# A change to a kernel

A Trainium2 kernel in raw Bass. Each change is traced through the code before it is run; then its result is given, and at the end why.

## The inputs

From the reference program:

~~~python
D_MODEL = 1024
BATCH = 1
SEQ = 256
DEPTH = 2
N_A_LAYERS = DEPTH // 2
N_B_LAYERS = DEPTH - N_A_LAYERS
Q_BLOCK = 128
NEG_INF = -1e30
NORM_EPS = 1e-6
NSA_HEADS = 16
NSA_GROUPS = 4
NSA_HPG = NSA_HEADS // NSA_GROUPS
NSA_DH = 64
CMP_BLOCK = 32
CMP_STRIDE = 16
CMP_HIDDEN = 256
SLC_BLOCK = 64
SLC_TOP = 16
WINDOW = 512
FORCE_SCORE = 1e4
NSA_IN_WIDTH = NSA_HEADS * NSA_DH + 6 * NSA_GROUPS * NSA_DH + 3 * NSA_HEADS
MLA_HEADS = 8
QK_NOPE = 128
QK_ROPE = 64
MLA_V = 128
Q_LORA = 384
KV_LORA = 256
ROPE_THETA = 10000.0
FFN_HIDDEN = -(-8 * D_MODEL // (3 * 256)) * 256
_gather_bg = jax.vmap(jax.vmap(lambda src, idx: src[idx]))
N_MIXERS = 2
D_FF = 2816
CONV_WIDTH = 31
N_HEADS = 8
HEAD_DIM = 64
QK_WIDTH = N_HEADS * 2 * HEAD_DIM
V_WIDTH = N_HEADS * 2 * HEAD_DIM
RMS_EPS = 1e-6
SUBLN_EPS = 1e-5
LN_EPS = 1e-5
N_CONV_LAYERS = (DEPTH + 1) // 2
N_ATTN_LAYERS = DEPTH // 2
_drawn_inputs = setup_inputs
def setup_inputs(seed=0):
    out = dict(first_inputs(seed))
    for name, value in second_inputs(seed + 1).items():
        if name != "x":
            out[name + "_2"] = value
    return out
def setup_inputs(seed=0):
    import zlib
    import numpy as np
    out = dict(_drawn_inputs(seed))
    spreads = {}
    factors = {'a_attn_norm': 3.271,
     'a_q_norm': 7.081,
     'a_kcmp_norm': 8.0,
     'a_kslc_norm': 8.0,
     'a_kwin_norm': 8.0,
     'a_cmp_pos_k': 8.0,
     'a_cmp_pos_v': 4.598,
     'a_cmp_k_b1': 8.0,
     'a_cmp_v_b1': 8.0,
     'kv_norm': 7.716,
     'kv_c_norm': 7.987,
     'kv_k_norm': 8.0,
     'b_attn_norm': 8.0,
     'b_q_a_norm': 8.0,
     'b_q_norm': 8.0,
     'conv_b_pw1_2': 21.299,
     'conv_ln_b_2': 22.686,
     'attn_lambda_q1_2': 30.94,
     'attn_subln_g_2': 21.968,
     'ffn_norm_pre_2': 6.706,
     'ffn_norm_post_2': 8.0,
     'mix_norm_pre_2': 4.996,
     'mix_norm_post_2': 6.871,
     'conv_b_dw_2': 8.0,
     'conv_ln_g_2': 8.0,
     'conv_b_pw2_2': 8.0,
     'attn_lambda_q2_2': 8.0,
     'attn_lambda_k2_2': 8.0}
    for name, (base, spread) in spreads.items():
        noise = np.random.default_rng([zlib.crc32(name.encode()), seed]).standard_normal(out[name].shape)
        drawn = base * np.exp(spread * noise) if base else spread * noise
        out[name] = jnp.asarray(drawn.astype(out[name].dtype))
    for name, factor in factors.items():
        out[name] = (out[name] * factor).astype(out[name].dtype)
    return out
~~~

## The kernel

This version passes the check below. Parts that the changes do not touch are left out, as marked.

~~~python
from contextlib import ExitStack
import numpy as np
import concourse.bass as bass
from concourse import mybir
ALU = mybir.AluOpType
ACT = mybir.ActivationFunctionType
F32 = mybir.dt.float32
F32R = mybir.dt.float32r
AX = mybir.AxisListType.X
P = 128
T = 256
NT = T // P
D = 1024
DC = D // P
EPS = 1e-6
LN_EPS = 1e-5
# ... lines 17 to 37 left out
AHEAD = 5
BEHIND = 3
H3 = 8
# ... lines 41 to 46 stand in the diff
U_QKV, U_WO, U_F6, U_END = 141, 149, 152, 174
UNITS = U_END + 2
COLS = [("attn_norm", 8), ("kv_norm", 8), ("b_attn_norm", 8), ("ffn_norm", 16), ("ffn_pre", 32),
# ... lines 50 to 57 left out
NCOLS = _at
# ... lines 59 to 61 left out
for _n, _w in (("ident", 128), ("ones", 128), ("causal", 512), ("mask", 512), ("dist", 512),
# ... lines 63 to 94 left out
        before = max([last.get(b, -1) for row in banks for b in row])
# ... lines 96 to 143 left out
def build(nc, stream, cols_d, rows_d, wide_d, taps_d, x_d, const_d, out_d):
    ctx = ExitStack()
    with ctx:
        def sb(name, shape, dt=F32):
            return ctx.enter_context(nc.sbuf_tensor(name, shape, dt))
        def sem(name):
            return ctx.enter_context(nc.semaphore(name))
        raw = sb("raw", [P, 2, UNIT])
        whi = sb("whi", [P, 2, UNIT], F32R)
        wlo = sb("wlo", [P, 2, UNIT], F32R)
        x = sb("x", [P, NT, D])
        xn = sb("xn", [P, NT, D])
        hthi = sb("hthi", [P, DC, T], F32R)
        htlo = sb("htlo", [P, DC, T], F32R)
# ... lines 158 to 160 left out
        hidhi = sb("hidhi", [P, 2, T], F32R)
        hidlo = sb("hidlo", [P, 2, T], F32R)
        wide = sb("wide", [P, 2, D])
        cols = sb("cols", [P, NCOLS])
# ... lines 165 to 176 left out
        lam = sb("lam", [P, 8])
# ... lines 178 to 180 left out
        bank = [ctx.enter_context(nc.psum_tensor(f"bank{i}", [P, 512], F32)) for i in range(8)]
        acc, tp, gub = bank[0:4], bank[4:6], bank[6:8]
        spare_banks = {RD[name] + 2 + j: (gub if name in INTO_GUB else acc)[j] for name in INTO_GUB + INTO_ACC for j in range(2)}
        def round_bank(r):
            return spare_banks.get(r, tp[r % 2])
        ident = const[:, KO["ident"]:KO["ident"] + P]
        ones = const[:, KO["ones"]:KO["ones"] + P]
        def col(name, i=0):
            return cols[:, CO[name] + i:CO[name] + i + 1]
# ... lines 190 to 196 left out
        conv_c = proj[:, 2304:4352].rearrange("p (c n) -> p c n", c=8)
        conv_s = proj[:, 4352:6400].rearrange("p (c n) -> p c n", c=8)
        conv_r = proj[:, 6400:6912].rearrange("p (c n) -> p c n", c=2)
        tap_w = {c: (tr[:, 2048 + 1024 * (c - BY_DVE):3072 + 1024 * (c - BY_DVE)] if c < 7 else att[:, 0:1024])
                 .rearrange("p (g q n) -> p g q n", g=STACK, q=SHIFTS) for c in range(BY_DVE, 8)}
        stacked = [v.rearrange("p (g n) -> p g n", g=STACK) for v in (
# ... lines 203 to 209 stand in the diff
        sq1 = att[:, 0:NT * 24 * 64].rearrange("p (t n) -> p t n", t=NT)
        blk = tr[:, 6144:6144 + 1920]
        kd = tr[:, 6144:8192].rearrange("p (t g d n) -> p t g d n", t=NT, g=8, d=2)
# ... lines 213 to 221 left out
        blkhi = hthi[:, :, :].rearrange("p c n -> p (c n)")[:, 0:1920]
        blklo = htlo[:, :, :].rearrange("p c n -> p (c n)")[:, 0:1920]
# ... lines 224 to 234 left out
        junk = [proj[:, 2304 + i * PITCH:2304 + (i + 1) * PITCH] for i in range(6)]
# ... lines 236 to 238 left out
        gate_up_bank = [b[:, :].rearrange("p (h n) -> p h n", h=2) for b in gub]
        s_sc = att[:, 0:1024].rearrange("p (i b n) -> p i b n", i=2, b=2)
        s_pr = att[:, 1024:2048].rearrange("p (i b n) -> p i b n", i=2, b=2)
# ... lines 242 to 247 stand in the diff
        s_hia, s_hib = sem("hi_a_done"), sem("hi_b_done")
        s_loa, s_lob = sem("lo_a_done"), sem("lo_b_done")
        s_usea, s_useb = sem("piece_a_used"), sem("piece_b_used")
        s_act, s_dve = sem("act_own"), sem("dve_own")
        s_x = sem("x_updated")
        s_std, s_rs = sem("std_done"), sem("rstd_done")
        s_gu, s_cgu = sem("gate_up_scaled"), sem("pw1_scaled")
        s_fin = sem("ffn_bank_finished")
        s_tr = sem("transposed")
        s_tf = [sem("transpose_bank_taken_0"), sem("transpose_bank_taken_1")]
        s_thi = sem("operand_hi_done")
        s_eva, s_evd = sem("step_taken_by_act"), sem("step_taken_by_dve")
        s_silu, s_hf, s_hh, s_hid = sem("silu_done"), sem("hidden_full"), sem("hidden_hi"), sem("hidden_done")
        s_fg = sem("gained_output_ready")
        s_half = sem("first_tile_done")
        s_sco, s_bia, s_exp, s_prob = sem("scores_done"), sem("scores_biased"), sem("exp_done"), sem("probs_done")
        s_pv = sem("values_summed")
        s_oh, s_ol, s_od = sem("output_hi_done"), sem("output_lo_done"), sem("output_taken")
        s_pss, s_phs = sem("post_square_summed"), sem("post_halves_added")
        s_pw, s_sig, s_glu = sem("pw1_gate_done"), sem("sigmoid_done"), sem("glu_done")
        s_out = sem("stored")
        s_tap, s_gtd = sem("tap_weights_loaded"), sem("gated_stored")
        s_stk = [sem(f"stacked_{i}") for i in range(SLOTS)]
        s_dw, s_cc = sem("chunk_convolved"), sem("chunk_biased")
        ev = {name: sem(name) for name in (
            "blk_ready", "sq1_ready", "ss1_ready", "qn_ready", "kd_ready",
            "hx_ready", "vz_ready", "gelu_in", "gelu_sig", "gelu_ready", "w2_done", "kcd_ready",
# ... lines 275 to 281 stand in the diff
        def pw1_ready(eng, u, m, c):
            if m == 0:
                eng.wait_ge(s_pw, sum(1 for w in PW1 for mm, q in enumerate(w) if mm == 0 and q % 2 and q <= 2 * c + 1))
            elif m == 1:
                eng.wait_ge(s_usea, u + 1)
            else:
                eng.wait_ge(s_useb, u + 1)
# ... lines 289 to 297 stand in the diff
            sp.dma_start(const[:, P:], const_d[:, P:NKEEP]).then_inc(s_ldk, 16)
            sp.dma_start(rows[:, :], rows_d[0].partition_broadcast(P)).then_inc(s_ldr, 16)
            sp.dma_start(biasc, const_d[:, NKEEP:NCONST]).then_inc(s_ldbc, 16)
            with sp.Fori(1, UNITS // 2) as i:
                for j in range(2):
                    sp.wait_ge(s_loa, i * 2 + (j - 1))
                    sp.dma_start(raw[:, j, 0:UA], stream[i * 2 + j, :, 0:UA]).then_inc(s_lda[j], 16)
                    sp.wait_ge(s_lob, i * 2 + (j - 1))
                    sp.dma_start(raw[:, j, UA:UNIT], stream[i * 2 + j, :, UA:UNIT]).then_inc(s_ldb[j], 16)
            for j in range(2):
                sp.wait_ge(s_lda[j], 16 * (UNITS // 2))
                sp.wait_ge(s_ldb[j], 16 * (UNITS // 2))
            for j in range(2):
                sp.wait_ge(s_x, 4 * UPDATES - 2 + 2 * j)
                sl = slice(j * 512, (j + 1) * 512)
                sp.dma_start(out_d.rearrange("(t p) n -> p t n", p=P)[:, :, sl], x[:, :, sl]).then_inc(s_out, 16)
            sp.wait_ge(s_out, 32)
        @block.gpsimd
        def _(pool):
# ... lines 317 to 322 left out
            for n in range(7):
                if n == 0:
                    pool.wait_ge(ev["cm1"], 1)
                if n == 2:
                    pool.wait_ge(s_ol, 16)
                    pool.wait_ge(s_x, 12)
# ... lines 329 to 354 left out
        def _(act):
            n = dict(own=0, thi=0)
            def own(ins):
                n["own"] += 1
                ins.then_inc(s_act, 1)
                act.wait_ge(s_act, n["own"])
            def hi_a(u, i=0):
                s = u % 2
                act.wait_ge(s_lda[s], i * 16 + 16 * (u // 2 + 1))
                if u >= 2:
                    act.wait_ge(s_usea, i * 2 + (u - 1))
                nc.scalar.activation(whi[:, s, 0:UA], raw[:, s, 0:UA], ACT.Copy).then_inc(s_hia, 1)
            def hi_b(u, i=0):
                s = u % 2
                act.wait_ge(s_ldb[s], i * 16 + 16 * (u // 2 + 1))
                if u >= 2:
                    act.wait_ge(s_useb, i * 2 + (u - 1))
                nc.scalar.activation(whi[:, s, UA:UNIT], raw[:, s, UA:UNIT], ACT.Copy).then_inc(s_hib, 1)
# ... lines 373 to 387 left out
            def evict(u, dst, m):
# ... lines 389 to 391 left out
                for j, (c, w) in enumerate(STEPS[u][2]):
                    ins = nc.scalar.activation(dst(0, u, c, w), acc[banks[0][j]][:, 0:w], ACT.Copy, scale=rs[:, NORM:NORM + 1])
                ins.then_inc(s_eva, 1)
            def sqrt_table():
                nc.scalar.activation(lam[:, 6:7], ident[:, 0:1], ACT.Sqrt)
            def sqrt(name, cnt, dim, eps, at=0):
# ... lines 398 to 400 left out
                nc.scalar.activation(std[0:r, at:at + cnt], ss[0:r, at:at + cnt], ACT.Sqrt,
                                     scale=1.0 / dim, bias=eps).then_inc(s_std, 1)
            def norm(m):
# ... lines 404 to 421 stand in the diff
                                                   scale=1.0 if gain is None else gain)
                    ins.then_inc(s_thi, 1)
            def ffn(fi, m):
                f = FUNITS[fi]
# ... lines 426 to 431 stand in the diff
                    act.wait_ge(s_gu, i * 2 + (FC * fi + j + 1))
                    nc.scalar.activation(sg[:, j, :], gu[:, j, 0:T], ACT.Silu).then_inc(s_silu, 1)
# ... lines 434 to 467 left out
            def attention(kind, besides={}):
                base, cnt = ITEM0[kind], NITEM[kind]
                def post(i):
                    g = base + i
                    if kind == "nsa" and i % 4 == 3:
                        act.wait_ge(s_pv, g + 1)
                        nc.scalar.activation(hthi[:, i // 4, :], gub[(i // 4) % 2][:, 0:T], ACT.Copy).then_inc(s_oh, 1)
                    if kind == "mla":
                        act.wait_ge(s_pv, g + 1)
                        nc.scalar.activation(hthi[:, i, :], gub[i % 2][:, 0:T], ACT.Copy).then_inc(s_oh, 1)
# ... lines 478 to 488 left out
                for i in range(cnt + LAG):
# ... lines 490 to 492 left out
                    if i < cnt:
                        act.wait_ge(s_bia, g + 1)
                        act.wait_ge(s_tr, item_round(kind, i - 2) + 1 if i >= 2 else RD[kind])
                        for b in range(2):
                            nk = {"nsa": P * (i % 2 + 1), "mla": P * (b + 1), "diff": T}[kind]
                            ins = nc.scalar.activation(s_pr[:, g % 2, b, 0:nk], s_sc[:, g % 2, b, 0:nk], ACT.Exp,
                                                       scale=1.0 if kind == "nsa" else -1.0,
                                                       bias=nmax[:, g % 2, b:b + 1],
                                                       accum_out=lsum[:, g % 2, b:b + 1])
                        ins.then_inc(s_exp, 1)
                    if 1 <= i <= cnt:
# ... lines 504 to 506 left out
                        if g >= 2:
                            act.wait_ge(s_pv, g - 1)
# ... lines 509 to 518 stand in the diff
                    r = RD["kcvc"] + 1
                    act.wait_ge(s_tr, r + 1)
                    for b in range(2):
                        src = tp[r % 2][64 * b:64 * b + 64, :].rearrange("p (a n) -> p a n", a=2)
                        nc.scalar.activation(kc2[0:64, 1, :, b, :], src, ACT.Copy)
                        ins = nc.scalar.activation(kc2[64:128, 1, :, b, 0:T - 1], src[:, :, 1:T], ACT.Copy)
                    ins.then_inc(s_tf[r % 2], 1)
            hi_b(U_CMP)
            hi_a(U_CMP + 1)
            act.wait_ge(s_evd, plan[U_IN + 6][3])
            act.wait_ge(s_eva, plan[U_IN + 6][2])
# ... lines 530 to 546 left out
            for q in range(4):
                ins = nc.scalar.activation(att[:, q * GJ:(q + 1) * GJ], tp[r % 2][:, q * GJ:(q + 1) * GJ], ACT.Identity,
                                           bias=col("b1", q))
# ... lines 550 to 605 left out
            operand("op_bq", [(c, col("b_attn_norm", c)) for c in range(DC)], U_KVA + 1,
                    after_first=lambda: evict(U_KVA, lambda t, u, c, w: kva[:, t, c:c + w], 2))
# ... lines 608 to 664 left out
            for r in range(4):
                rr = RD["k2"] + r
                act.wait_ge(s_tr, rr + 1)
                nc.scalar.activation(kT2[:, 2 * r:2 * r + 2, :], tp[rr % 2][:, :].rearrange("p (a n) -> p a n", a=2),
                                     ACT.Copy, scale=col("knope")).then_inc(s_tf[rr % 2], 1)
            for r in range(2):
                rr = RD["kpe"] + r
                act.wait_ge(s_tr, rr + 1)
                nc.scalar.activation(kpT[:, 2 * r:2 * r + 2, :], tp[rr % 2][:, :].rearrange("p (a n) -> p a n", a=2),
                                     ACT.Copy).then_inc(s_tf[rr % 2], 1)
# ... lines 675 to 690 left out
            def biased(c):
                act.wait_ge(s_dw, c - BY_DVE + 1)
                nc.scalar.activation(conv_c[:, c, :], conv_bank[c], ACT.Identity, bias=col("b_dw", c)).then_inc(s_cc, 1)
            for w, chunks in enumerate(PW1):
                u = U_PW1 + w
                if w > 0:
                    hi_b(u)
                hi_a(u + 1)
                if w == 0:
                    norm(5)
                for q in chunks:
                    if q % 2:
                        c = q // 2
                        act.wait_ge(s_cgu, c + 1)
                        nc.scalar.activation(sg[:, c % 2, :], gu[:, c % 2, T:2 * T], ACT.Sigmoid,
                                             bias=col("b_pw1", 8 + c)).then_inc(s_sig, 1)
# ... lines 707 to 709 left out
                biased(c)
            for q in range(4):
                act.wait_ge(ev["centred"], q + 1)
# ... lines 713 to 720 stand in the diff
                for c in (2 * q, 2 * q + 1):
                    ins = nc.scalar.activation(conv_s[:, c, :], conv_c[:, c, :], ACT.Silu, scale=col("ln_g", c),
                                               bias=col("ln_b", c))
                own(ins)
                h = slice(2 * q, 2 * q + 2)
                nc.scalar.activation(hthi[:, h, :], conv_s[:, h, :], ACT.Copy).then_inc(ev["conv_hi"], 1)
            mixer_out(U_PW2)
            post_mixer(1)
            hi_b(U_F4)
            operand("op_f4", [(c, col("ffn_pre", 8 + c)) for c in range(DC)], U_F4)
            ffn(3, 6)
# ... lines 732 to 738 stand in the diff
            operand("op_qkv", [(c, col("mix_pre", 8 + c)) for c in range(DC)], U_QKV)
            def k3_copies(first):
                act.wait_ge(ev["kz_zeroed"], 2)
                for r in (first, first + 1):
                    rr = RD["k3"] + r
                    act.wait_ge(s_tr, rr + 1)
                    for m in range(2):
                        ins = nc.scalar.activation(
                            kz[m * 64:(m + 1) * 64, m, 2 * r:2 * r + 2, :],
                            tp[rr % 2][m * 64:(m + 1) * 64, :].rearrange("p (a n) -> p a n", a=2), ACT.Copy)
                    ins.then_inc(s_tf[rr % 2], 1)
            for u in range(U_QKV, U_QKV + 8):
                step(u, lambda t, u, c, w: p3[:, t, (u - U_QKV) * PITCH + c:(u - U_QKV) * PITCH + c + w], 8, u == U_QKV)
                if u == U_QKV + 1:
                    act.wait_ge(ev["lam_sum"], 1)
                    nc.scalar.activation(lam[:, 2:4], lam[:, 0:2], ACT.Exp).then_inc(ev["lam_exp"], 1)
# ... lines 755 to 767 left out
        def _(pe):
# ... lines 769 to 775 left out
            def busy(cnt, of=hthi, out=gub[1]):
                for _ in range(cnt):
                    nc.tensor.matmul(out[:, 0:T], of[:, 0, 0:P], of[:, 1, :], start=True, stop=True)
# ... lines 779 to 788 left out
            def operand(name, src, nchunks):
                rounds(name, (nchunks + 1) // 2, P,
                       lambda q: [(P, P, src(t, 2 * q + j)) for j in range(min(2, nchunks - 2 * q)) for t in range(NT)])
# ... lines 792 to 806 left out
            def operand_in_two(name, src, there, spare=(0, 0)):
# ... lines 808 to 820 left out
                busy(spare[0], hidhi)
                one(0)
                one(1)
                busy(spare[1], hidhi)
                return hi_ready, all_turned, lo_ready
            def x_operand_in_two(name, m):
                def there(q):
# ... lines 828 to 834 stand in the diff
                def there(q):
# ... lines 836 to 842 stand in the diff
                r = RD[name]
                pe.wait_ge(s_rs, RSTD[f"n{m}"] + 1)
                bank_free(r)
                for t in range(NT):
                    ins = nc.tensor.matmul(tp[r % 2][:, t * P:(t + 1) * P],
                                           rs[:, NORM + t:NORM + t + 1].to_broadcast([P, P]), ident, start=True, stop=True)
# ... lines 849 to 853 left out
            def step(u, k0=0, ready=None):
# ... lines 855 to 860 left out
                pe.wait_ge(s_loa, u + 1)
                used_a = b_ready = False
                for k in range(kk):
# ... lines 864 to 868 left out
                    for t in range(NT):
                        for j, (c, w) in enumerate(pieces):
                            sl = slice(k * pitch + c, k * pitch + c + w)
                            lhs = slice(t * P, (t + 1) * P)
                            ins = mm3(acc[banks[t][j]][:, 0:w], hthi[:, k0 + k, lhs], htlo[:, k0 + k, lhs],
                                      whi[:, s, sl], wlo[:, s, sl], k == 0, k == kk - 1)
                    if (k + 1) * pitch >= UA and not used_a:
# ... lines 876 to 878 left out
            def step_in_two(u, ready):
                hi_ready, all_turned, lo_ready = ready
                kk, pitch, pieces = STEPS[u]
                s, w = u % 2, pieces[-1][1]
                banks, before, _, _ = plan[u]
# ... lines 884 to 893 stand in the diff
                    for t in range(NT):
                        sl, lhs = slice(k * pitch, k * pitch + w), slice(t * P, (t + 1) * P)
                        nc.tensor.matmul(acc[banks[t][0]][:, 0:w], hthi[:, k, lhs], whi[:, s, sl], start=k == 0, stop=False)
                        nc.tensor.matmul(acc[banks[t][0]][:, 0:w], hthi[:, k, lhs], wlo[:, s, sl], start=False, stop=False)
                    if k == 1:
                        all_turned()
                for k in range(kk):
                    lo_ready(k)
                    for t in range(NT):
                        sl, lhs = slice(k * pitch, k * pitch + w), slice(t * P, (t + 1) * P)
                        ins = nc.tensor.matmul(acc[banks[t][0]][:, 0:w], htlo[:, k, lhs], whi[:, s, sl], start=False,
                                               stop=k == kk - 1)
                    if (k + 1) * pitch >= UA and k * pitch < UA:
                        ins.then_inc(s_usea, 1)
                ins.then_inc(s_useb, 1)
            def step_by_tile(u, hi, lo, k0):
# ... lines 910 to 912 left out
                pe.wait_ge(s_loa, u + 1)
# ... lines 914 to 929 left out
            def gate_up_first(f, ready):
                hi_ready, all_turned, lo_ready = ready
                s = f % 2
                pe.wait_ge(s_loa, f + 1)
                for k in range(DC):
                    hi_ready(k)
                    for half in range(2):
                        out, at = gub[0][:, half * T:(half + 1) * T], half * 1024 + k * P
                        nc.tensor.matmul(out, whi[:, s, at:at + P], hthi[:, k, :], start=k == half == 0, stop=False,
                                         skip_group_check=True)
                        nc.tensor.matmul(out, wlo[:, s, at:at + P], hthi[:, k, :], start=False, stop=False,
                                         skip_group_check=True)
                    if k == 1:
                        all_turned()
                for k in range(DC):
                    lo_ready(k)
                    for half in range(2):
                        out, at = gub[0][:, half * T:(half + 1) * T], half * 1024 + k * P
                        ins = nc.tensor.matmul(out, whi[:, s, at:at + P], htlo[:, k, :], start=False, stop=k == DC - 1,
                                               skip_group_check=True)
                ins.then_inc(s_usea, 1)
            def gate_up(f, c, i=0, halfway=None):
                s, b = (f + c) % 2, c % 2
                pe.wait_ge(s_loa, i * 2 + (f + c + 1))
# ... lines 954 to 961 left out
            def down(f, fi, c, i=0, start=False, stop=False):
# ... lines 963 to 965 left out
                for j in range(2):
                    for t in range(NT):
                        lhs, sl = slice(t * P, (t + 1) * P), slice(UA + j * 512, UA + (j + 1) * 512)
                        nc.tensor.matmul(acc[2 * t + j][:, :], hidhi[:, b, lhs], whi[:, s, sl], start=start, stop=False,
                                         skip_group_check=True)
                        nc.tensor.matmul(acc[2 * t + j][:, :], hidhi[:, b, lhs], wlo[:, s, sl], start=False, stop=False,
                                         skip_group_check=True)
# ... lines 973 to 988 left out
            def down_prev(f, fi, i):
# ... lines 990 to 992 left out
                for t in range(NT):
                    for j in range(2):
                        lhs, sl = slice(t * P, (t + 1) * P), slice(UA + j * 512, UA + (j + 1) * 512)
                        for a, w in ((hidhi, whi), (hidhi, wlo), (hidlo, whi)):
                            ins = nc.tensor.matmul(acc[2 * t + j][:, :], a[:, 1, lhs], w[:, s, sl], start=False, stop=False,
                                                   skip_group_check=True)
# ... lines 999 to 1079 left out
            pe.wait_ge(s_ldi, 16)
# ... lines 1081 to 1083 left out
            pe.wait_ge(s_eva, plan[U_IN + 3][2])
            pe.wait_ge(s_evd, plan[U_IN + 3][3])
# ... lines 1086 to 1091 left out
            for w in range(3):
                u = U_CMP + w
                s = u % 2
                for m in range(12 if w < 2 else 8):
                    e = 12 * w + m
                    v = e // 16
                    if m == 0:
                        pe.wait_ge(s_loa, u + 1)
# ... lines 1100 to 1215 left out
            for w, chunks in enumerate(PW1):
                u = U_PW1 + w
                s = u % 2
                pe.wait_ge(s_loa, u + 1)
# ... lines 1220 to 1249 left out
            mean_of(range(4, 6))
            convolve(7)
            mean_of(range(6, 8)).then_inc(ev["mean_done"], 1)
# ... lines 1253 to 1261 stand in the diff
            ffn(3, 6)
            ffn(4, 7)
            step_in_two(U_QKV, x_operand_in_two("op_qkv", 8))
# ... lines 1265 to 1276 left out
            busy(24, hidhi, acc[3])
# ... lines 1278 to 1283 left out
        def _(dve):
            n = dict(own=0)
            V = nc.vector
            def own(ins):
                n["own"] += 1
                ins.then_inc(s_dve, 1)
                dve.wait_ge(s_dve, n["own"])
            def lo_a(u, i=0):
                s = u % 2
                dve.wait_ge(s_hia, i * 2 + (u + 1))
                V.tensor_tensor(wlo[:, s, 0:UA], raw[:, s, 0:UA], whi[:, s, 0:UA].bitcast(F32), ALU.subtract)\
                    .then_inc(s_loa, 1)
# ... lines 1296 to 1322 left out
            def add_steps(first):
                for u in range(first, first + 3):
                    step(u)
                    a, w = (u - first) * PITCH, STEPS[u][2][0][1]
                    for t in range(NT):
                        ins = V.tensor_tensor(x[:, t, a:a + w], x[:, t, a:a + w], acc[plan[u][0][t][0]][:, 0:w], ALU.add)
                        if u == first + 2:
                            ins.then_inc(s_x, 2)
                    if u < first + 2:
                        ins.then_inc(s_evd, 1)
            def rstd(name, cnt, r=P, at=0):
                dve.wait_ge(s_std, RSTD[name] + 1)
                V.reciprocal(rs[0:r, at:at + cnt], std[0:r, at:at + cnt]).then_inc(s_rs, 1)
# ... lines 1336 to 1338 left out
                copied_rows(name)
            def copied_rows(name):
                r = RD[name]
# ... lines 1342 to 1352 stand in the diff
                                                     scalar=gain, in1=hi[:, dst, :].bitcast(F32),
                                                     op0=ALU.mult, op1=ALU.subtract)
                    ins.then_inc(s_tf[r % 2], 1)
            both = rb[:, :].unsqueeze(1).to_broadcast([P, 2, T])
            def ffn(fi, m):
                f = FUNITS[fi]
                def chunk(j, i=0, first=False):
                    lo_a(f + j + 1, i)
# ... lines 1361 to 1372 left out
                    V.tensor_copy(hidhi[:, j, :], hidf[:, j, :]).then_inc(s_hh, 1)
# ... lines 1374 to 1381 left out
            def add_ffn(f):
                for j in range(2):
                    for t in range(NT):
# ... lines 1385 to 1389 left out
                        V.tensor_tensor(x[:, t, sl], x[:, t, sl], acc[2 * t + j][:, :], ALU.add).then_inc(s_x, 1)
            def post_ffn(k, row):
# ... lines 1392 to 1411 left out
                for j in range(2):
                    for t in range(NT):
                        add_scaled(t, slice(j * 512, (j + 1) * 512)).then_inc(s_x, 1)
# ... lines 1415 to 1417 left out
            def add_first_half(k):
                for q in range(2):
# ... lines 1420 to 1422 left out
                    ins.then_inc(s_x, 1)
            def add_second_half(k):
                dve.wait_ge(s_fg, POST_BASE[k] + POST_PIECES[k])
                for t in range(NT):
                    add_scaled(t, slice(512, 1024)).then_inc(s_x, 1)
# ... lines 1428 to 1456 left out
            def attention(kind, besides={}):
                base, cnt = ITEM0[kind], NITEM[kind]
                def bias(i):
# ... lines 1460 to 1508 left out
                def post(i):
                    if kind == "nsa" and i % 4 == 3:
                        c = i // 4
                        dve.wait_ge(s_oh, c + 1)
                        V.tensor_tensor(htlo[:, c, :], gub[c % 2][:, 0:T], hthi[:, c, :].bitcast(F32), ALU.subtract)\
                            .then_inc(s_ol, 1)
                    if kind == "mla":
                        dve.wait_ge(s_oh, 8 + i + 1)
                        V.tensor_tensor(htlo[:, i, :], gub[i % 2][:, 0:T], hthi[:, i, :].bitcast(F32), ALU.subtract)\
                            .then_inc(s_ol, 1)
                for i in range(cnt + LAG):
                    if i < cnt:
                        bias(i)
                    if 1 <= i <= cnt:
                        probs(i - 1)
                    if i in besides:
# ... lines 1525 to 1533 stand in the diff
                    for half in range(2):
                        src = kc2[:, v, :, :, :].rearrange("p a b n -> p (a b) n").rearrange("p g (j c r) -> p g j c r", c=8, r=2)
                        src = src[:, :, half:half + NCMP, :, 0].rearrange("p g j c -> p c g j")
                        at = (v * 16 + half * 8) * GJ
                        pos = cols[:, CO["pos"] + v * 16 + half * 8:CO["pos"] + v * 16 + half * 8 + 8]
                        ins = V.tensor_tensor(blk[:, at:at + 8 * GJ].rearrange("p (c g j) -> p c g j", c=8, g=G1), src,
                                              pos.unsqueeze(2).unsqueeze(3).to_broadcast([P, 8, G1, NCMP]), ALU.add)
                own(ins)
            for u in range(U_IN, U_IN + 7):
                step(u, lambda t, u, c, w: p1[:, t, (u - U_IN) * PITCH + c:(u - U_IN) * PITCH + c + w], 0, u == U_IN,
                     blocks if u == U_IN + 5 else None)
                if u == U_IN + 4:
                    r = RD["kcvc"]
                    dve.wait_ge(s_tr, r + 1)
                    for b in range(2):
                        src = tp[r % 2][64 * b:64 * b + 64, :].rearrange("p (a n) -> p a n", a=2)
# ... lines 1550 to 1553 left out
            for v in range(2):
                h = slice(v * 16 * GJ, (v + 1) * 16 * GJ)
                own(V.tensor_copy(blkhi[:, h], blk[:, h]))
                V.tensor_tensor(blklo[:, h], blk[:, h], blkhi[:, h].bitcast(F32), ALU.subtract).then_inc(ev["blk_ready"], 1)
# ... lines 1558 to 1585 left out
            for r in range(4):
                rr = RD["q1"] + r
                dve.wait_ge(s_tr, rr + 1)
                V.tensor_scalar(qT[:, 2 * r:2 * r + 2, :], tp[rr % 2][:, :].rearrange("p (a n) -> p a n", a=2),
                                col("q_norm"), DH ** -0.5, ALU.mult, ALU.mult).then_inc(s_tf[rr % 2], 1)
# ... lines 1591 to 1713 left out
            for r in range(4):
                rr = RD["q2"] + r
                dve.wait_ge(s_tr, rr + 1)
                V.tensor_scalar(qT[:, 2 * r:2 * r + 2, :], tp[rr % 2][:, :].rearrange("p (a n) -> p a n", a=2),
                                col("qnope"), None, ALU.mult).then_inc(s_tf[rr % 2], 1)
# ... lines 1719 to 1749 left out
            for w, chunks in enumerate(PW1):
# ... lines 1751 to 1755 left out
                for m, q in enumerate(chunks):
                    if q % 2:
# ... lines 1758 to 1762 left out
                        V.scalar_tensor_tensor(out=conv_u[:, c, PAD:PAD + T], in0=gu[:, c % 2, 0:T], scalar=col("b_pw1", c),
# ... lines 1764 to 1769 left out
            dve.wait_ge(ev["mean_done"], 1)
            mean = mean_bank.unsqueeze(1).to_broadcast([P, 2, T])
            for q in range(4):
# ... lines 1773 to 1784 stand in the diff
                    dve.wait_ge(ev["conv_hi"], q)
                    V.tensor_tensor(htlo[:, h, :], conv_s[:, h, :], hthi[:, h, :].bitcast(F32), ALU.subtract)\
                        .then_inc(ev["conv_lo"], 1)
            dve.wait_ge(s_ldw[1], 16)
            mixer_out(U_PW2, 1, 2, lambda sl: wide[:, 1, sl])
            operand("op_f4", [(c, col("ffn_pre", 8 + c)) for c in range(DC)])
            ffn(3, 6)
            post_ffn(2, 3)
            operand("op_f5", [(c, col("ffn_pre", 16 + c)) for c in range(DC)])
# ... lines 1794 to 1796 left out
            operand("op_qkv", [(c, col("mix_pre", 8 + c)) for c in range(DC)])
            lv = rows[:, RO["lambda"]:RO["lambda"] + 256].rearrange("p (a b n) -> p a b n", a=2, b=2)
            own(V.tensor_tensor(lamt[:, :].rearrange("p (a n) -> p a n", a=2), lv[:, :, 0, :], lv[:, :, 1, :], ALU.mult))
            V.tensor_reduce(lam[:, 0:2], lamt[:, :].rearrange("p (a n) -> p a n", a=2), AX, ALU.add).then_inc(ev["lam_sum"], 1)
# ... lines 1801 to 1830 left out
def chunks(w, pitch=None):
# ... lines 1832 to 1948 left out
~~~

## The check

Each version is built for the chip and then run in the instruction-level simulator with its race detector on. The run must end, and the outputs must be finite and agree with the reference within bounds. A version can fail by a data race, a semaphore race, a deadlock, NaN or inf, wrong values, a read of memory that it has not written, or a refusal by the build. The simulator fills memory that was never written with NaN and refuses most reads of bytes that still belong to an earlier tile. The race detector takes semaphore waits and drains, with what follows from them, as order. Queue order serves between TensorE's matmuls and transposes, except in the row-tile case below; on another engine it does not order a compute instruction's write after an earlier compute instruction's read, whatever the distance. It also counts as data races, when nothing orders them, two engines on one PSUM bank and 32-partition quadrant, reads included; two matmuls from different row tiles of one tiling mode into one bank and quadrant; and two Pool instructions in which different Q7 cores both read or both write the same 16 partitions, the cores being counted from each operand's start partition. A wait on an engine's compute instruction covers its earlier compute instructions. Most reads of SBUF or PSUM bytes last written under another tensor's name are refused, padding included.

## Change 1, to the kernel above

~~~diff
--- before.py
+++ after.py
@@ -41,6 +41,7 @@
 LAMBDA_INIT = 0.8 - 0.6 * float(np.exp(-0.3))
 UNIT, UA = 3072, 2048
 PITCH = UNIT // DC
+U0 = 2 * PITCH
 U_IN, U_CMP, U_OUT, U_F1 = 0, 7, 10, 13
 U_KVA, U_QA, U_KVB, U_QB, U_MO, U_F2 = 35, 36, 37, 39, 41, 44
 U_F3, U_PW1, U_PW2, U_F4, U_F5 = 66, 88, 94, 97, 119
@@ -203,7 +204,7 @@
             xn[:, :, :].rearrange("p t n -> p (t n)")[:, 0:STACK * UPITCH], proj[:, 4352:4352 + STACK * UPITCH], att[:, 1024:1024 + STACK * UPITCH])]
         gated = nc.dram_tensor("gated", (8, P, UPITCH), F32, kind="Internal").ap()
         conv_bank = {c: acc[(c - BY_DVE) % 4][:, (c - BY_DVE) // 4 * T:((c - BY_DVE) // 4 + 1) * T] for c in range(BY_DVE, 8)}
-        mean_bank, var_bank = tp[0][:, 0:T], tp[1][:, 0:T]
+        mean_bank, var_cols, root_bank = tp[0][:, 0:T], tp[1][:, 0:NT], tp[0][:, T:2 * T]
         diff_o = proj[:, 0:NT * D].rearrange("p (t n) -> p t n", t=NT)
         qT = tr[:, 0:2048].rearrange("p (c n) -> p c n", c=8)
         kz = tr[:, 2048:6144].rearrange("p (m g n) -> p m g n", m=2, g=8)
@@ -242,6 +243,8 @@
         s_pt = att[:, 2048:3072].rearrange("p (i n) -> p i n", i=2)
         s_ldx, s_ldc, s_ldk, s_ldr = sem("x_loaded"), sem("cols_loaded"), sem("const_loaded"), sem("rows_loaded")
         s_ldi, s_ldbc = sem("identity_loaded"), sem("compressed_bias_loaded")
+        s_ldn, s_ld0 = sem("first_gain_loaded"), sem("first_rows_loaded")
+        s_hi0, s_lo0, s_ldx1 = sem("first_rows_hi"), sem("first_rows_lo"), sem("x_second_half_loaded")
         s_lda = [sem("piece_a_loaded_0"), sem("piece_a_loaded_1")]
         s_ldb = [sem("piece_b_loaded_0"), sem("piece_b_loaded_1")]
         s_ldw = [sem("wide_loaded_0"), sem("wide_loaded_1")]
@@ -275,7 +278,7 @@
             "gates_ready", "cs0", "cs1", "cm0", "cm1", "ce0", "ce1", "cp0", "cp1", "kz_zeroed",
             "ckv_ready", "qa_ready", "k2_sq", "k2_ss", "q2_sq", "q2_ss", "k2n_ready", "q2n_ready", "kpe_ready",
             "qpe_ready", "conv_early", "mean_done", "centred", "sq_ready", "var_done",
-            "conv_std", "lny_ready", "conv_hi", "conv_lo",
+            "conv_std", "conv_rstd", "conv_rows", "lny_ready", "conv_hi", "conv_lo",
             "lam_sum", "lam_exp", "sub_ready")}
         plan = projection_plan()
         block = ctx.enter_context(nc.Block())
@@ -289,9 +292,12 @@
         @block.sync
         def _(sp):
             sp.dma_start(const[:, 0:P], const_d[:, 0:P]).then_inc(s_ldi, 16)
-            sp.dma_start(x[:, :, :], x_d.rearrange("(t p) n -> p t n", p=P)).then_inc(s_ldx, 16)
-            sp.dma_start(raw[:, 0, 0:UA], stream[0, :, 0:UA]).then_inc(s_lda[0], 16)
-            sp.dma_start(cols[:, :], cols_d).then_inc(s_ldc, 16)
+            sp.dma_start(cols[:, 0:DC], cols_d[:, 0:DC]).then_inc(s_ldn, 16)
+            sp.dma_start(x[:, :, 0:512], x_d.rearrange("(t p) n -> p t n", p=P)[:, :, 0:512]).then_inc(s_ldx, 16)
+            sp.dma_start(raw[:, 0, 0:U0], stream[0, :, 0:U0]).then_inc(s_ld0, 16)
+            sp.dma_start(x[:, :, 512:], x_d.rearrange("(t p) n -> p t n", p=P)[:, :, 512:]).then_inc(s_ldx1, 16)
+            sp.dma_start(raw[:, 0, U0:UA], stream[0, :, U0:UA]).then_inc(s_lda[0], 16)
+            sp.dma_start(cols[:, DC:], cols_d[:, DC:]).then_inc(s_ldc, 16)
             sp.dma_start(raw[:, 0, UA:UNIT], stream[0, :, UA:UNIT]).then_inc(s_ldb[0], 16)
             sp.dma_start(raw[:, 1, 0:UA], stream[1, :, 0:UA]).then_inc(s_lda[1], 16)
             sp.dma_start(raw[:, 1, UA:UNIT], stream[1, :, UA:UNIT]).then_inc(s_ldb[1], 16)
@@ -404,18 +410,21 @@
                 for t in range(NT):
                     if m == 0:
                         act.wait_ge(s_ldx, 16)
+                        act.wait_ge(s_ldx1, 16)
                     else:
                         act.wait_ge(s_x, 4 * m + t - 1)
                     ins = nc.scalar.activation(xn[:, t, :], x[:, t, :], ACT.Square, accum_out=ss[:, NORM + t:NORM + t + 1])
                 own(ins)
                 sqrt(f"n{m}", 2, D, EPS, NORM)
-            def operand(name, chunks, free, after_first=None, out=hthi):
+            def operand(name, chunks, free, after_first=None, out=hthi, between={}):
                 if free:
                     act.wait_ge(s_useb, free)
                 for a in range(0, len(chunks), 2):
                     r = RD[name] + a // 2
                     if a == 2 and after_first is not None:
                         after_first()
+                    if a in between:
+                        between[a]()
                     act.wait_ge(s_tr, r + 1)
                     for j, (dst, gain) in enumerate(chunks[a:a + 2]):
                         ins = nc.scalar.activation(out[:, dst, :], round_bank(r)[:, j * T:(j + 1) * T], ACT.Copy,
@@ -426,6 +435,8 @@
                 def chunk(j, i=0, first=False):
                     if first:
                         norm(m)
+                        if f == U_F5:
+                            hi_b(f)
                     else:
                         hi_a(f + j + 1, i)
                         hi_b(f + j, i)
@@ -509,10 +520,16 @@
                         nc.scalar.activation(s_pt[:, g % 2, 0:w], tp[r % 2][:, 0:w], ACT.Copy).then_inc(s_tf[r % 2], 1)
                     if i in besides:
                         besides[i]()
-            hi_a(0)
+            def first_rows():
+                act.wait_ge(s_ld0, 16)
+                nc.scalar.activation(whi[:, 0, 0:U0], raw[:, 0, 0:U0], ACT.Copy).then_inc(s_hi0, 1)
+                act.wait_ge(s_ldn, 16)
+                act.wait_ge(s_ldi, 16)
+            def further_rows():
+                act.wait_ge(s_lda[0], 16)
+                nc.scalar.activation(whi[:, 0, U0:UA], raw[:, 0, U0:UA], ACT.Copy).then_inc(s_hia, 1)
+            operand("op_attn", [(c, col("attn_norm", c)) for c in range(DC)], 0, between={0: first_rows, 4: further_rows})
             act.wait_ge(s_ldc, 16)
-            act.wait_ge(s_ldi, 16)
-            operand("op_attn", [(c, col("attn_norm", c)) for c in range(DC)], 0)
             for u in range(U_IN, U_IN + 7):
                 step(u, lambda t, u, c, w: p1[:, t, (u - U_IN) * PITCH + c:(u - U_IN) * PITCH + c + w], 0, u == U_IN)
                 if u == U_IN + 4:
@@ -713,8 +730,8 @@
                 h = slice(2 * q, 2 * q + 2)
                 nc.scalar.activation(conv_s[:, h, :], conv_c[:, h, :], ACT.Square).then_inc(ev["sq_ready"], 1)
             act.wait_ge(ev["var_done"], 1)
-            nc.scalar.activation(conv_r[:, 0, :], var_bank, ACT.Sqrt, bias=LN_EPS)\
-                .then_inc(ev["conv_std"], 1)
+            nc.scalar.activation(conv_r[:, 0, 0:NT], var_cols, ACT.Sqrt, bias=LN_EPS).then_inc(ev["conv_std"], 1)
+            nc.scalar.activation(lam[:, 6:7], ident[:, 0:1], ACT.Silu)
             act.wait_ge(s_useb, U_PW2)
             for q in range(4):
                 act.wait_ge(ev["lny_ready"], q + 1)
@@ -732,7 +749,6 @@
             post_ffn(2, U_F4)
             hi_a(U_F5 + 1)
             operand("op_f5", [(c, col("ffn_pre", 16 + c)) for c in range(DC)], U_F5)
-            hi_b(U_F5)
             ffn(4, 7)
             post_ffn(3, U_F5)
             hi_b(U_QKV)
@@ -828,7 +844,7 @@
                     if m in AFTER_POST:
                         pe.wait_ge(s_x, 4 * m - 3 + (0, 1, 3, 3)[q])
                     elif q % 2 == 0:
-                        pe.wait_ge(s_x, 4 * m - 2 + q) if m else pe.wait_ge(s_ldx, 16)
+                        pe.wait_ge(s_x, 4 * m - 2 + q) if m else pe.wait_ge((s_ldx, s_ldx1)[q // 2], 16)
                 return operand_in_two(name, lambda t, c: x[:, t, c * P:(c + 1) * P], there,
                                       (18, 2) if m in AFTER_POST else (0, 0))
             def x_operand(name, m):
@@ -836,7 +852,7 @@
                     if m in AFTER_POST:
                         pe.wait_ge(s_x, 4 * m - 3 + (0, 1, 3, 3)[q])
                     elif q % 2 == 0:
-                        pe.wait_ge(s_x, 4 * m - 2 + q) if m else pe.wait_ge(s_ldx, 16)
+                        pe.wait_ge(s_x, 4 * m - 2 + q) if m else pe.wait_ge((s_ldx, s_ldx1)[q // 2], 16)
                 return operand_ahead(name, lambda t, c: x[:, t, c * P:(c + 1) * P], there,
                                      (18, 10) if m in AFTER_POST else (0, 0))
             def norm_rows(name, m):
@@ -884,10 +900,15 @@
                 if before >= 0:
                     pe.wait_ge(s_eva, plan[before][2])
                     pe.wait_ge(s_evd, plan[before][3])
-                pe.wait_ge(s_loa, u + 1)
+                if u == U_IN:
+                    pe.wait_ge(s_lo0, 1)
+                else:
+                    pe.wait_ge(s_loa, u + 1)
                 b_ready = False
                 for k in range(kk):
                     hi_ready(k)
+                    if u == U_IN and k == 2:
+                        pe.wait_ge(s_loa, 1)
                     if k * pitch + w > UA and not b_ready:
                         pe.wait_ge(s_lob, u + 1)
                         b_ready = True
@@ -1253,9 +1274,17 @@
             for c in range(8):
                 if c % 2 == 0:
                     pe.wait_ge(ev["sq_ready"], c // 2 + 1)
-                ins = nc.tensor.matmul(var_bank, ones, conv_s[:, c, :], start=c == 0, stop=c == 7)
+                for t in range(NT):
+                    ins = nc.tensor.matmul(var_cols[:, t:t + 1], conv_s[:, c, t * P:(t + 1) * P], ones[:, 0:1],
+                                           start=c == t == 0, stop=c == 7, skip_group_check=True)
             ins.then_inc(ev["var_done"], 1)
-            busy(40, hidhi)
+            busy(4, hidhi)
+            pe.wait_ge(ev["conv_rstd"], 1)
+            for t in range(NT):
+                ins = nc.tensor.matmul(root_bank[:, t * P:(t + 1) * P], conv_r[:, 1, t:t + 1].to_broadcast([P, P]), ident,
+                                       start=True, stop=True)
+            ins.then_inc(ev["conv_rows"], 1)
+            busy(20, hidhi)
             step(U_PW2, ready=lambda k: pe.wait_ge(ev["conv_lo"], k // 2 + 1) if k % 2 == 0 else None)
             for u in range(U_PW2 + 1, U_PW2 + 3):
                 step(u)
@@ -1342,11 +1371,13 @@
                 dve.wait_ge(s_tr, r + 1)
                 V.tensor_copy(rb[:, :], tp[r % 2][:, 0:T]).then_inc(s_tf[r % 2], 1)
                 dve.wait_ge(s_tf[r % 2], r // 2 + 1)
-            def operand(name, chunks, after_first=None, hi=hthi, lo=htlo):
+            def operand(name, chunks, after_first=None, hi=hthi, lo=htlo, between={}):
                 for a in range(0, len(chunks), 2):
                     r = RD[name] + a // 2
                     if a == 2 and after_first is not None:
                         after_first()
+                    if a in between:
+                        between[a]()
                     dve.wait_ge(s_thi, OPN[name] + a // 2 + 1)
                     for j, (dst, gain) in enumerate(chunks[a:a + 2]):
                         ins = V.scalar_tensor_tensor(out=lo[:, dst, :], in0=round_bank(r)[:, j * T:(j + 1) * T],
@@ -1525,9 +1556,15 @@
                         besides[i]()
                     if i >= LAG:
                         post(i - LAG)
-            lo_a(0)
+            def first_rows():
+                dve.wait_ge(s_hi0, 1)
+                V.tensor_tensor(wlo[:, 0, 0:U0], raw[:, 0, 0:U0], whi[:, 0, 0:U0].bitcast(F32), ALU.subtract).then_inc(s_lo0, 1)
+                dve.wait_ge(s_ldn, 16)
+            def further_rows():
+                dve.wait_ge(s_hia, 1)
+                V.tensor_tensor(wlo[:, 0, U0:UA], raw[:, 0, U0:UA], whi[:, 0, U0:UA].bitcast(F32), ALU.subtract).then_inc(s_loa, 1)
+            operand("op_attn", [(c, col("attn_norm", c)) for c in range(DC)], between={0: first_rows, 4: further_rows})
             dve.wait_ge(s_ldc, 16)
-            operand("op_attn", [(c, col("attn_norm", c)) for c in range(DC)])
             def blocks():
                 dve.wait_ge(s_tf[(RD["kcvc"] + 1) % 2], (RD["kcvc"] + 1) // 2 + 1)
                 for v in range(2):
@@ -1773,12 +1810,13 @@
                 h = slice(2 * q, 2 * q + 2)
                 V.tensor_tensor(conv_c[:, h, :], conv_c[:, h, :], mean, ALU.subtract).then_inc(ev["centred"], 1)
             dve.wait_ge(ev["conv_std"], 1)
-            own(V.reciprocal(conv_r[:, 1, :], conv_r[:, 0, :]))
+            V.reciprocal(conv_r[:, 1, 0:NT], conv_r[:, 0, 0:NT]).then_inc(ev["conv_rstd"], 1)
             dve.wait_ge(ev["centred"], 4)
+            dve.wait_ge(ev["conv_rows"], 1)
             for q in range(5):
                 if q < 4:
                     h = slice(2 * q, 2 * q + 2)
-                    V.tensor_tensor(conv_c[:, h, :], conv_c[:, h, :], conv_r[:, 1, :].unsqueeze(1).to_broadcast([P, 2, T]),
+                    V.tensor_tensor(conv_c[:, h, :], conv_c[:, h, :], root_bank.unsqueeze(1).to_broadcast([P, 2, T]),
                                     ALU.mult).then_inc(ev["lny_ready"], 1)
                 if q >= 1:
                     h = slice(2 * q - 2, 2 * q)
~~~

### Trace

1. Hunks in order.
- `U0 = 2 * PITCH` = 768, the first two k rows of a unit.
- Views: `var_cols` = tp[1] columns 0:2, `root_bank` = tp[0] columns 256:512; `mean_bank` stays tp[0] 0:256.
- Semaphores `s_ldn, s_ld0, s_hi0, s_lo0, s_ldx1`, plus events `conv_rstd`, `conv_rows`.
- SP: cols, x and piece A of unit 0 are each loaded in two parts.
- ACT: `norm` gains a wait; `operand` gains `between`; `hi_b(U_F5)` moves into `ffn`; `first_rows`/`further_rows` replace `hi_a(0)`; the conv Sqrt shrinks to [P,2] and a dummy Silu follows.
- PE: x waits split; `step_in_two` waits split for U_IN; variance by column, then a broadcast into `root_bank`; busy counts.
- DVE: mirrored `between`; `lo_a(0)` split; reciprocal on [P,2]; the multiply reads PSUM.

2. Loads of unit 0. `raw[:, 0, 0:768]` counts on `s_ld0`, `raw[:, 0, 768:2048]` on `s_lda[0]`. SP's final wait is `16 * (UNITS // 2)` = 16*88. Increments on `s_lda[0]` are one initial plus 87 loop trips, 88 in all, because the new DMA has its own semaphore. At i=1, j=0 SP waits `s_loa` >= 1 before overwriting raw slot 0. That increment is on DVE's `further_rows`, whose completion covers the earlier DVE read of 0:768, and ACT's reads precede through `s_hi0` and `s_hia`. The refill is ordered. Only one DMA is in flight on `s_lda[0]` when 16 is awaited, so partial counts cannot mix.

3. Do the counts shift? `further_rows` gives `s_hia` 1 and `s_loa` 1, as `hi_a(0)` and `lo_a(0)` did. `lo_a(1)` waits `s_hia` >= 2 and `hi_a(2)` waits `s_lda[0]` >= 32: unchanged. The first-row pieces have separate semaphores.

4. Does PE read split weights too early? In `step_in_two`, pitch is 384. k=0 reads from 0 and k=1 from 384, ending by 768: covered by `s_lo0`, which follows `s_hi0`, so both wlo and whi are written. k=2 starts at 768 and waits `s_loa` >= 1, which follows `s_hia`. k=5 would reach 2304 > 2048 and keeps its `s_lob` wait. The later low-half loop comes after all of these. The line that calls U_IN on PE is left out; a plain `step` would still wait `s_loa` >= 1.

5. Could the split hang? ACT: `s_ld0`, first cast, `s_ldn`, `s_ldi`, round 0 (a=0), round 1 (a=2), then `further_rows`, before the wait on round 2. DVE runs the same order with `s_thi`. PE issues rounds 0 and 1, then k=0 and k=1 need only those rounds and `s_lo0`; `all_turned` after k=1 issues the rest. At k=2 PE needs `s_loa` = 1, which DVE reaches without round 2. No cycle appears. The body of `operand_in_two` is partly left out, but its visible tail `one(0)`, `one(1)` agrees.

6. x halves: q=0 takes chunks 0,1 and q=1 chunks 2,3, columns 0:512, after `s_ldx`. q=2 indexes `(s_ldx, s_ldx1)[1]` and q=3 follows on the same queue. `norm(0)` reads whole rows of x and waits both semaphores.

7. cols: `attn_norm` is the first entry of COLS, width 8, so `cols[:, 0:DC]` holds exactly those gains. ACT and DVE both wait `s_ldn` in their `first_rows`, before the first gain use. Both wait `s_ldc` after the operand, before later columns. ACT still gets `s_ldi` before any visible read of ident.

8. `hi_b(U_F5)` now follows `norm(7)`. Can `norm(7)` wait on something that needs that cast? It waits `s_x` 27 and 28, made by DVE's `post_ffn(2, 3)`, which precedes DVE's op_f5 operand. The moved call still precedes `hi_b(U_F5 + 1)` from chunk 1, so `s_hib` keeps its order. SP's refill of a later piece B waits only on later counts of `s_lob`; nothing loops back.

9. Variance matmuls. lhsT is `conv_s[:, c, t*128:...]` [128,128], rhs `ones[:, 0:1]` [128,1], output `var_cols[:, t:t+1]` [128,1], all fp32. `start=c == t == 0` is true only at c=0, t=0. The Trainium skill's PSUM page says this clears the whole bank's bits over the written quadrants, and a matmul without it overwrites where the bit is clear. So column 1 at c=0 overwrites; c=1..7 accumulate in both columns. Only one clearing happens, so neither sum is lost. Token t*128+m lands on partition m, column t. The constant column of `ones` must equal the old matrix's row sums; its contents are left out, but the old all-token sum into every partition used the same values.

10. Root chain: ACT waits `var_done`, writes `conv_r[:, 0, 0:2]`; DVE waits `conv_std`, writes `conv_r[:, 1, 0:2]`; PE waits `conv_rstd` and reads `conv_r[:, 1, t:t+1].to_broadcast([P, P])` against ident. Output[m,n] = r[n] at column t*128+n, the layout the multiply expects. This is the shape of `norm_rows`. Each t has `start=True`; the second clears bits, not the data of the first.

11. Bank tp[0]: does PE write while DVE reads the mean? All four centring instructions precede the reciprocal on DVE, and `conv_rstd` on it covers them. PE's write therefore follows. DVE then reads `root_bank` after `conv_rows`. The next PE work is `busy(20, hidhi)` into gub[1] and `step(U_PW2)` into acc. At k=6 that step waits `conv_lo` >= 4, issued on DVE after the last multiply, so later tp[0] rounds come after the reads.

12. Bank tp[1]: ACT's read of `var_cols` precedes `conv_std`, hence `conv_rstd`, on which PE waited. No later PE write can meet it.

13. Removed `own` on the reciprocal: the multiply no longer reads `conv_r`, and PE's wait replaces that hazard. Its `conv_c` overwrite still follows ACT's Square reads through `conv_std`, and the centring writes through `centred` >= 4. One PSUM input in the tensor_tensor is legal for VectorE.

14. The dummy Silu writes `lam[:, 6:7]`, the cell that `sqrt_table` already uses; the visible lam traffic uses columns 0 to 3. Readers of column 6 in left-out lines are not visible, and none appears in the printed text.

15. Forecast: no fault found. The riskiest access is DVE's multiply from `root_bank`, sharing tp[0] with the mean; `pe.wait_ge(ev["conv_rstd"], 1)` closes its start, and `conv_lo` in `step(U_PW2)` its end. The split start-up is closed by `s_lo0` and the `k == 2` wait. The version should pass, with left-out PE lines the remaining uncertainty.

Verdict before the run: it passes the check (chance of passing: 88 in 100).

### Result

The version passed the check.

## Why change 1 passed

A near version failed with a semaphore race:

~~~text
SemaphoreRace: PE (I-1849) waits for semaphore $100 x_loaded >= 16, which can be met by SP (I-54) (incremented it to 16) and also by SP (I-56) (incremented it to 32): on hardware the wait may pass after either.
~~~

From that version to this one:

~~~diff
--- before.py
+++ after.py
@@ -245,5 +245,5 @@
         s_ldi, s_ldbc = sem("identity_loaded"), sem("compressed_bias_loaded")
         s_ldn, s_ld0 = sem("first_gain_loaded"), sem("first_rows_loaded")
-        s_hi0, s_lo0 = sem("first_rows_hi"), sem("first_rows_lo")
+        s_hi0, s_lo0, s_ldx1 = sem("first_rows_hi"), sem("first_rows_lo"), sem("x_second_half_loaded")
         s_lda = [sem("piece_a_loaded_0"), sem("piece_a_loaded_1")]
         s_ldb = [sem("piece_b_loaded_0"), sem("piece_b_loaded_1")]
@@ -296,5 +296,5 @@
             sp.dma_start(x[:, :, 0:512], x_d.rearrange("(t p) n -> p t n", p=P)[:, :, 0:512]).then_inc(s_ldx, 16)
             sp.dma_start(raw[:, 0, 0:U0], stream[0, :, 0:U0]).then_inc(s_ld0, 16)
-            sp.dma_start(x[:, :, 512:], x_d.rearrange("(t p) n -> p t n", p=P)[:, :, 512:]).then_inc(s_ldx, 16)
+            sp.dma_start(x[:, :, 512:], x_d.rearrange("(t p) n -> p t n", p=P)[:, :, 512:]).then_inc(s_ldx1, 16)
             sp.dma_start(raw[:, 0, U0:UA], stream[0, :, U0:UA]).then_inc(s_lda[0], 16)
             sp.dma_start(cols[:, DC:], cols_d[:, DC:]).then_inc(s_ldc, 16)
@@ -410,5 +410,6 @@
                 for t in range(NT):
                     if m == 0:
-                        act.wait_ge(s_ldx, 32)
+                        act.wait_ge(s_ldx, 16)
+                        act.wait_ge(s_ldx1, 16)
                     else:
                         act.wait_ge(s_x, 4 * m + t - 1)
@@ -844,5 +845,5 @@
                         pe.wait_ge(s_x, 4 * m - 3 + (0, 1, 3, 3)[q])
                     elif q % 2 == 0:
-                        pe.wait_ge(s_x, 4 * m - 2 + q) if m else pe.wait_ge(s_ldx, 16 + 8 * q)
+                        pe.wait_ge(s_x, 4 * m - 2 + q) if m else pe.wait_ge((s_ldx, s_ldx1)[q // 2], 16)
                 return operand_in_two(name, lambda t, c: x[:, t, c * P:(c + 1) * P], there,
                                       (18, 2) if m in AFTER_POST else (0, 0))
@@ -852,5 +853,5 @@
                         pe.wait_ge(s_x, 4 * m - 3 + (0, 1, 3, 3)[q])
                     elif q % 2 == 0:
-                        pe.wait_ge(s_x, 4 * m - 2 + q) if m else pe.wait_ge(s_ldx, 16 + 8 * q)
+                        pe.wait_ge(s_x, 4 * m - 2 + q) if m else pe.wait_ge((s_ldx, s_ldx1)[q // 2], 16)
                 return operand_ahead(name, lambda t, c: x[:, t, c * P:(c + 1) * P], there,
                                      (18, 10) if m in AFTER_POST else (0, 0))
~~~

The easiest place to break was the split load of x: two DMAs in flight together, and a PE wait meant for the first alone. `pe.wait_ge((s_ldx, s_ldx1)[q // 2], 16)` keeps it right. q=0 waits on `s_ldx`, which only the `x[:, :, 0:512]` DMA raises; q=2 waits on `s_ldx1`, which only the `x[:, :, 512:]` DMA raises.

The near version raised `s_ldx` from both DMAs and waited for `16 + 8 * q`: 16 at q=0, 32 at q=2. Its run reports that PE's wait for `x_loaded >= 16` can be met by I-54 and also by I-56. The message names no source line, but `x_loaded` is `s_ldx`: in the printed lines of the near version only the two x DMAs raise it, and PE's only wait on it for 16 is the one at q=0.

The rule is in the message and agrees with the Trainium skill's DMA page: SDMA engines finish independently, so two in-flight DMAs sharing a semaphore can fill the count with the first not fully landed. PE could then transpose stale bytes of columns 0:512; on a chip this is not run. ACT's `norm(0)` reads whole rows, so it now waits on both semaphores. Before the change one DMA loaded all of x on `s_ldx`, so 16 had one meaning.

The trace in hindsight. The forecast was right. Step 6 decided it: q=0 waits on `s_ldx`, q=2 on `s_ldx1`, and `norm(0)` on both. It mapped chunks 0 to 3 to columns 0:512 correctly but did not say why the halves need separate semaphores. Step 2 gave that reason only for `s_lda[0]`: "partial counts cannot mix". Step 9 misstates one condition: the old matmul summed `ones[k, m] * conv_s[k, n]` over k and the new one sums `conv_s[k, m] * ones[k, 0]`, so column 0 of `ones` must equal each column of the old matrix, not its row sums; the verdict does not turn on it. Recounted: 1 + 87 = 88 increments, `norm(7)` waits for 27 and 28, `conv_lo` reaches 4 at k=6.

Step 4 takes pitch 384 for U_IN although that `STEPS` entry is left out; step 5 leans on the partly printed `operand_in_two`; step 9 assumes the contents of `ones`; step 14 cannot see every reader of lam column 6. The pass settles these doubts for the simulator.

To carry over. When one load is split into two DMAs in flight together, check that a wait meant for the first half is on a semaphore that the second half does not raise, and that a reader of the whole waits for both.
